# A change to a kernel

A Trainium2 kernel in Tile. Each change is traced through the code before it is run; then its result is given, and at the end why.

## The inputs

From the reference program:

~~~python
D_MODEL = 1024
BATCH = 1
SEQ = 256
DEPTH = 2
DEC_BATCH = 8
DEC_SEQ = 1
PAST_LEN = 1024
PAGE_SIZE = 128
F32 = jnp.float32
RET_HEADS = 4
RET_DK = 128
RET_DV = 128
RET_CHUNK = 128
ROPE_BASE = 10000.0
SSD_HEADS = 16
SSD_HEAD_DIM = 64
SSD_GROUPS = 2
SSD_STATE = 128
SSD_CONV = 4
SSD_CHUNK = 128
SSD_INNER = SSD_HEADS * SSD_HEAD_DIM
SSD_CONV_DIM = SSD_INNER + 2 * SSD_GROUPS * SSD_STATE
SWA_Q_HEADS = 8
SWA_KV_HEADS = 2
SWA_HEAD_DIM = 64
WINDOW = 128
SWA_QBLK = 128
N_BUCKETS = 32
BUCKET_MAX_DIST = 128
D_FF = ((8 * D_MODEL // 3 + 255) // 256) * 256
ALPHA = (2 * DEPTH) ** 0.25
BETA = (8 * DEPTH) ** -0.25
EPS = 1e-5
IN_SIZES = (RET_HEADS * RET_DK, RET_HEADS * RET_DK, RET_HEADS * RET_DV, RET_HEADS * RET_DV,
            SSD_INNER, SSD_CONV_DIM, SSD_HEADS,
            SWA_Q_HEADS * SWA_HEAD_DIM, SWA_KV_HEADS * SWA_HEAD_DIM, SWA_KV_HEADS * SWA_HEAD_DIM,
            3 * D_MODEL)
N_IN = sum(IN_SIZES)
~~~

The reference program's inputs, by name, type and shape:

~~~text
x_prompt: float32 [1, 256, 1024]
x_sample: float32 [8, 1, 1024]
state_ret: float32 [2, 8, 4, 128, 128]
state_ssm: float32 [2, 8, 16, 64, 128]
state_conv: float32 [2, 8, 3, 1536]
cache_swa_k: float32 [2, 8, 128, 2, 64]
cache_swa_v: float32 [2, 8, 128, 2, 64]
w_in: float32 [2, 1024, 8464]
conv_w: float32 [2, 4, 1536]
conv_b: float32 [2, 1536]
dt_bias: float32 [2, 16]
a_log: float32 [2, 16]
d_skip: float32 [2, 16]
ssd_norm_w: float32 [2, 1024]
sinks: float32 [2, 8]
rel_bias: float32 [32, 8]
w_br_ret: float32 [2, 512, 1024]
w_br_ssd: float32 [2, 1024, 1024]
w_br_swa: float32 [2, 512, 1024]
w_out: float32 [2, 1024, 1024]
ln1_g: float32 [2, 1024]
ln1_b: float32 [2, 1024]
ln2_g: float32 [2, 1024]
ln2_b: float32 [2, 1024]
w_ffn_gate: float32 [2, 1024, 2816]
w_ffn_up: float32 [2, 1024, 2816]
w_ffn_down: float32 [2, 2816, 1024]
~~~

## The kernel

This version passes the check below. Parts that the changes do not touch are left out, as marked.

~~~python
import math
from contextlib import ExitStack, nullcontext
import numpy as np
import concourse.bass as bass
import concourse.tile as tile
from concourse import mybir
from concourse._compat import with_exitstack
F32 = mybir.dt.float32
F32R = mybir.dt.float32r
AF = mybir.ActivationFunctionType
ALU = mybir.AluOpType
AX = mybir.AxisListType
PSUM = bass.MemoryType.PSUM
DRAM = bass.MemoryType.DRAM
D = 1024
DEPTH = 2
SEQ = 256
NS = 8
T = SEQ + NS
KB = D // 128
N_IN = 8464
D_FF = 2816
KF = D_FF // 128
ALPHA = (2 * DEPTH) ** 0.25
EPS = 1e-5
PAST = 1024
NEG = -1e30
RSCALE = 128**-0.5
WARM = 32
CONV = 1536
QR, KR, VR, GR, ZZ, XBC, DT, QC, KC, GATE = 0, 512, 1024, 1536, 2048, 3072, 4608, 4624, 5136, 5392
def _bucket(dist):
    n, mx = 32, 128
    e = n // 2
    df = np.maximum(dist, 1).astype(np.float32)
    large = e + (np.log(df / np.float32(e)) / np.float32(math.log(mx / e)) * np.float32(n - e)).astype(np.int32)
    return np.where(dist < e, dist, np.minimum(large, n - 1))
def _constants():
    secs = {}
    p = np.arange(128)
    secs["ident"] = np.eye(128)
    secs["ones"] = np.ones((128, 128))
    half = 64
    inv = (10000.0 ** (-np.arange(half) / half)).astype(np.float32)
    pos = np.concatenate([np.arange(SEQ), np.full(NS, PAST)]).astype(np.float32)
    ang = (pos[None, :] * inv[:, None]).astype(np.float32).astype(np.float64)
    cos, sin = np.cos(ang), np.sin(ang)
    cosf = np.concatenate([cos, cos], 0)
    sinf = np.concatenate([-sin, sin], 0)
    secs["cos"], secs["sin"] = cosf, sinf
    i = np.arange(256)
    c0 = (i[None, :] >= p[:, None]).astype(np.float64)
    secs["mask"] = np.concatenate([c0, c0[:, :128]], 1)
# ... lines 54 to 83 left out
    for k, v in secs.items():
        off[k] = (at, v.shape[1])
        at += v.shape[1]
        cols.append(v)
    return np.ascontiguousarray(np.concatenate(cols, 1).astype(np.float32)), off
_CST, _OFF = _constants()
LOG_GAMMA = [math.log(1.0 - 2.0 ** (-5.0 - h)) for h in range(4)]
class Kern:
    def __init__(self, ctx, tc, a):
        self.ctx, self.tc, self.nc, self.a = ctx, tc, tc.nc, a
        self.last, self.after, self.credit = {}, (), 0
        E = ctx.enter_context
        self.cp = E(tc.tile_pool(name="cp", bufs=1))
        self.xp = E(tc.tile_pool(name="xp", bufs=1))
        self.wp = E(tc.tile_pool(name="wp", bufs=4))
        self.wps, self.nstrip = [self.wp], 0
        self.hp = E(tc.tile_pool(name="hp", bufs=3))
        self.hps, self.nsplit = [self.hp], 0
        self.gp = E(tc.tile_pool(name="gp", bufs=4))
        self.psg = E(tc.tile_pool(name="psg", bufs=4, space=PSUM))
        self.psm = E(tc.tile_pool(name="psm", bufs=4, space=PSUM))
        self.dp = E(tc.tile_pool(name="dp", bufs=2, space=DRAM))
    def mm(self, out, lhsT, rhs, start=True, stop=True):
        return self.nc.tensor.matmul(out, lhsT, rhs, start=start, stop=stop).ins
    def tr(self, out, in_):
        k = in_.shape[0]
        self.nc.tensor.transpose(out, in_, self.c("ident")[:k, :k])
    def c(self, name):
        at, n = _OFF[name]
        return self.cst[:, at : at + n]
    def act(self, out, in_, func=AF.Copy, bias=None, scale=1.0, accum=None):
        kw = {}
        if bias is not None:
            kw["bias"] = bias
        if accum is not None:
            kw["accum_out"] = accum
        i = self.nc.scalar.activation(out=out, in_=in_, func=func, scale=scale, **kw)
        self.last[func] = i.ins
        return i.ins
    def tt(self, out, a, b, op):
        return self.nc.vector.tensor_tensor(out=out, in0=a, in1=b, op=op).ins
    def mul(self, out, a, b):
        self.tt(out, a, b, ALU.mult)
    def add(self, out, a, b):
        self.tt(out, a, b, ALU.add)
    def sub(self, out, a, b):
        self.tt(out, a, b, ALU.subtract)
    def stt(self, out, a, s, b, op0, op1):
        return self.nc.vector.scalar_tensor_tensor(out=out, in0=a, scalar=s, in1=b, op0=op0, op1=op1).ins
    def ts(self, out, a, s1, op0, s2=None, op1=None):
        kw = {"op1": op1} if op1 is not None else {}
        self.nc.vector.tensor_scalar(out=out, in0=a, scalar1=s1, scalar2=s2, op0=op0, **kw)
    def dma(self, out, in_):
        return self.nc.gpsimd.dma_start(out, in_).ins
    def ld(self, out, in_):
        return self.nc.gpsimd.dma_start(out, in_).ins
    def pm(self, name):
        return self.psm.tile([128, 512], F32, tag="m", name=name)
    def pg(self, name):
        return self.psg.tile([128, 512], F32, tag="g", name=name)
    def strip(self, pieces, shape, name):
        pool = self.wps[self.nstrip % len(self.wps)]
        self.nstrip += 1
        t = pool.tile([128, 2048], F32, tag="w", bufs=4 if pool is self.wp else 2, name=name)
        v = t[:, : int(np.prod(shape))]
        if len(shape) == 2:
            v = v.rearrange("p (k c) -> p k c", k=shape[0])
        else:
            v = v.rearrange("p (k g c) -> p k g c", k=shape[0], g=shape[1])
        for lo, hi, ap in pieces:
            if len(shape) == 2:
                self.nc.sync.dma_start(v[lo:hi], ap)
            else:
                for g in range(shape[1]):
                    self.nc.sync.dma_start(v[lo:hi, :, g], ap[:, :, g])
        return v
    def wsplit(self, raw, shape, into=None):
        n = int(np.prod(shape))
        if into is None:
            pool = self.hps[self.nsplit % len(self.hps)]
            self.nsplit += 1
            into = tuple(pool.tile([128, 1024], F32R, tag=t, bufs=3 if pool is self.hp else 1, name=t) for t in ("wh", "wl"))
        h, l = into
        spec = {2: "p (a b) -> p a b", 3: "p (a b c) -> p a b c"}[len(shape)]
        kw = dict(zip("abc", shape))
        kw.pop("abc"[len(shape) - 1])
        hv, lv = h[:, :n].rearrange(spec, **kw), l[:, :n].rearrange(spec, **kw)
        hf = h[:, :n].bitcast(F32).rearrange(spec, **kw)
        with self.tc.high_priority(200):
            self.act(hv, raw)
            self.sub(lv, raw, hf)
        if len(shape) == 3:
            hv = h[:, :n].rearrange("p (a b) -> p a b", a=shape[0])
            lv = l[:, :n].rearrange("p (a b) -> p a b", a=shape[0])
        return hv, lv
    def wsplits(self, raws, shape):
        n = int(np.prod(shape))
        t = [self.hp.tile([128, 1024], F32R, tag=t, bufs=3, name=t) for t in ("wh", "wl")]
        return [self.wsplit(r, shape, tuple(x[:, i * n : (i + 1) * n] for x in t)) for i, r in enumerate(raws)]
    def mm3(self, ps, wh, wl, xh, xl, first, last):
        self.mm(ps, wh, xh, first, False)
        self.mm(ps, wh, xl, False, False)
        self.mm(ps, wl, xh, False, last)
    def xsplit(self, h, l, src):
        self.act(h, src)
        self.sub(l, src, h.bitcast(F32))
    def gemm(self, w, x, ps, first=True, last=True):
        wh, wl = w
        n = len(x)
        for k in range(n):
            self.mm3(ps, wh[:, k], wl[:, k], x[k][0], x[k][1], first and k == 0, last and k == n - 1)
    def load_x(self):
        nc, a, cp = self.nc, self.a, self.cp
        keep = _OFF["onehot"][0]
        self.cst = cp.tile([128, keep], F32, name="cst")
        nc.sync.dma_start(self.cst[:, 0:256], a["cst"][:, 0:256])
        self.xb = [self.xp.tile([128, KB, T + 2], F32R, name=f"x{c}") for c in "hl"]
        self.xw = [tuple(t[:, k] for t in self.xb) for k in range(KB)]
        self.x = [(h[:, :T], lo[:, :T]) for h, lo in self.xw]
        xt = [self.T4("xt")[:, :D] for _ in range(2)]
        xs = self.T4("xts")[:NS, :D]
        nc.sync.dma_start(xt[0], a["x_prompt"][0, 0:128])
        nc.sync.dma_start(xt[1], a["x_prompt"][0, 128:256])
        nc.sync.dma_start(xs, a["x_sample"][:, 0])
        self.neg = cp.tile([128, 128], F32R, name="neg")
        nc.vector.memset(self.neg.bitcast(F32), -1.0 / 128)
        self.par = [None] * DEPTH
        ps = self.pg("ps_warm")
        for _ in range(WARM):
            self.mm(ps[:, :128], self.neg, self.neg)
        bias = self.bias_table()
        next(bias)
        self.queue.append(bias)
        for k in range(KB):
            ps = self.pm("ps_x")
            for c in range(2):
                self.tr(ps[:, c * 128 : (c + 1) * 128], xt[c][:, k * 128 : (k + 1) * 128])
            self.tr(ps[:, SEQ:T], xs[:, k * 128 : (k + 1) * 128])
            with self.tc.high_priority(400):
                self.xsplit(*self.x[k], ps[:, :T])
        self.pump(1)
        self.eps = cp.tile([128, 2], F32, name="eps")
        self.alpha = [cp.tile([128, 128], F32R, name=f"al{c}") for c in "hl"]
        h, lo = self.alpha
        self.act(h, self.c("ident"), scale=ALPHA)
        self.stt(lo, self.c("ident"), ALPHA, h.bitcast(F32), ALU.mult, ALU.subtract)
        nc.vector.memset(self.eps[:, 0:1], EPS)
        nc.vector.memset(self.eps[:, 1:2], 4.0 * EPS)
    def load_const(self):
        nc, a = self.nc, self.a
        keep = _OFF["onehot"][0]
        nc.sync.dma_start(self.cst[:, 256:], a["cst"][:, 256:keep])
    def params(self, l):
        nc, a, cp = self.nc, self.a, self.cp
        slot = self.T2("par_rows")
        rows = slot[:100, :128]
        q = self.ld
        q(rows[0:48], a["conv_w"][l].rearrange("t (b c) -> (t b) c", c=128))
        q(rows[48:60], a["conv_b"][l].rearrange("(b c) -> b c", c=128))
        for n, nm in enumerate(("ln1_g", "ln1_b", "ln2_g", "ln2_b", "ssd_norm_w")):
            q(rows[60 + 8 * n : 68 + 8 * n], a[nm][l].rearrange("(b c) -> b c", c=128))
        ps = self.pm("ps_par")
        self.tr(ps[:, :100], rows)
        t = cp.tile([128, 100], F32, name=f"par{l}")
        self.act(t[:, :60], ps[:, :60], scale=0.5)
        self.act(t[:, 60:], ps[:, 60:100])
        row = slot[:1, 128:184]
        for nm, o, n in (("dt_bias", 0, 16), ("a_log", 16, 16), ("d_skip", 32, 16), ("sinks", 48, 8)):
            q(row[:, o : o + n], a[nm][l : l + 1])
        ph = self.pm("ps_head")
        self.mm(ph[:, 0:56], self.c("ones")[0:1], row)
        hd = cp.tile([128, 16 + 16 + 8 + 8], F32, name=f"head{l}")
        self.act(hd[:, 0:16], ph[:, 0:16])
        self.act(hd[:, 16:32], ph[:, 16:32], AF.Exp)
        for s in range(2):
            P = slice(s * 64, s * 64 + 64)
            self.act(hd[P, 32:40], ph[P, 32 + s : 48 : 2])
        self.act(hd[:, 40:48], ph[:, 48:56])
        self.par[l] = (t, hd)
    def bias_table(self):
        nc, a = self.nc, self.a
        keep = _OFF["onehot"][0]
        cs0 = self.T2("cs0")[:, : _CST.shape[1] - keep]
        self.ld(cs0, a["cst"][:, keep:])
        oh, sel = cs0[:32, 0:129], cs0[:8, 129:257]
        rb = self.S([32, 8], "rb")
        self.ld(rb, a["rel_bias"])
        row = self.T2("brow")[:8, :385]
        nc.gpsimd.memset(row[:, :383], NEG)
        self.ld(row[:, 383:385], a["sinks"].rearrange("l h -> h l"))
        yield
        ps = self.pm("ps_rb")
        self.mm(ps[:8, :129], rb, oh)
        nc.vector.tensor_copy(out=row[:, 127:256], in_=ps[:8, :129])
        self.bias_s = self.cp.tile([128, 131], F32, name="bias_s")
        ps = self.pm("ps_bs")
        self.mm(ps[:, :129], sel, row[:, 127:256])
        self.mm(ps[:, 129:131], sel, row[:, 383:385])
        self.act(self.bias_s, ps[:, :131])
        once = self.dp.tile([8, 383], F32, name="bias_row")
        self.ld(once, row[:, :383])
        self.bias = self.dp.tile([8, 128, 383], F32, name="bias")
        for h in range(0, 8, 4):
            self.ld(self.bias[h : h + 4], once[h : h + 4].unsqueeze(1).to_broadcast([4, 128, 383]))
        yield
    def ln_start(self, l, which):
        self.lnp = self.par[l][0], 60 + 16 * which
        par, g0 = self.lnp
        gb = par[:, g0 : g0 + 16].rearrange("p (b k) -> p k b", b=2)
        h, lo = (t[:, :, T : T + 2] for t in self.xb)
        self.nc.vector.tensor_copy(out=h, in_=gb)
        self.sub(lo, gb, h.bitcast(F32))
        with self.tc.issue_after(self.last[AF.Tanh]):
            self.act(self.rs[:, 0:1], self.eps[:, 0:1], AF.Sqrt)
    def residual(self, m, ps, sums, final=False):
        z, (h, lo) = self.z, self.x[m]
        par, g0 = self.lnp
        if final and m == KB - 1:
            self.pstat = self.pg("ps_sum"), self.pm("ps_var")
            self.by_token(self.pstat[1], sums, stop=False)
            sq = self.gp.tile([128, T], F32, tag="t", name="sq")
            self.act(z[m], ps)
            self.act(sq, z[m], AF.Square)
            self.add(self.s1, self.s1, z[m])
            self.by_token(self.pstat[0], self.s1)
            self.by_token(self.pstat[1], sq, start=False)
            self.act(z[m], z[m], AF.Copy, scale=par[:, g0 + m : g0 + m + 1])
            return
        self.stt(z[m], h.bitcast(F32), ALPHA, ps, ALU.mult, ALU.add)
        self.stt(z[m], lo.bitcast(F32), ALPHA, z[m], ALU.mult, ALU.add)
        if m == 0:
            self.z0 = self.gp.tile([128, T], F32R, tag="z0", bufs=1, name="z0")
# ... lines 316 to 319 left out
            if final:
                self.s1 = self.gp.tile([128, T], F32, tag="s1", bufs=1, name="s1")
                self.act(self.s1, z[0])
        elif m == 1:
            if not final:
                self.s1 = self.gp.tile([128, T], F32, tag="s1", bufs=1, name="s1")
            self.add(self.s1, self.s1 if final else z[0], z[1])
        else:
            self.add(self.s1, self.s1, z[m])
        if sums is not None:
            sq = sums if m == 0 else self.gp.tile([128, T], F32, tag="t", name="sq")
# ... lines 331 to 333 left out
        else:
            if m == 0:
                self.pvar = self.pm("ps_var")
            sq = self.gp.tile([128, T], F32, tag="t", name="sq")
            self.act(sq, z[m], AF.Square)
            self.mm(self.pvar[:, :T], self.c("ones"), sq, m == 0, m == KB - 1)
        g = par[:, g0 + m : g0 + m + 1]
        if final:
            self.act(z[m], z[m], AF.Copy, scale=g)
        else:
            self.act(h, z[m], AF.Copy, scale=g)
            self.stt(lo, z[m], g, h.bitcast(F32), ALU.mult, ALU.subtract)
    def shift(self, ps, first=False):
        self.mm(ps, self.neg, self.z0, first, True)
    def ln_stats(self, sums=None):
        gp = self.gp
# ... lines 350 to 352 left out
        ps = self.pm("ps_mu")
        self.mu_mm = self.mm(ps[:, :T], self.c("ones"), self.s1)
        nmu = self.nmu = gp.tile([128, T], F32, tag="s1", bufs=1, name="nmu")
        r = self.rstd = gp.tile([128, T], F32, tag="z0", bufs=1, name="rstd")
        v = self.pvar[:, :T]
        self.act(r, ps[:, :T], AF.Square, scale=1.0 / D)
        self.act(nmu, ps[:, :T], scale=-1.0 / D)
        self.stt(v, v, 1.0 / D, r, ALU.mult, ALU.subtract)
        self.rsqrt(r, v, 1.0, 0)
        with self.tc.issue_after(self.last[AF.Sqrt]):
            self.act(self.rs[:, 0:1], self.eps[:, 0:1], AF.Tanh)
    def ln_finish(self):
        par, g0 = self.lnp
        for k0 in range(0, KB, 2):
            zb = self.zt[:, k0 * T : (k0 + 2) * T].rearrange("p (k t) -> p k t", k=2)
            self.add(zb, zb, self.nmu.unsqueeze(1).to_broadcast([128, 2, T]))
            split = k0 in (6,)
            if split:
                self.mul(zb, zb, self.rstd.unsqueeze(1).to_broadcast([128, 2, T]))
            for k in (k0, k0 + 1):
                z, (h, lo) = self.z[k], self.x[k]
                g, b = (par[:, o + k : o + k + 1] for o in (g0, g0 + 8))
                if split:
                    self.act(h, z, AF.Identity, bias=b, scale=g)
                    i = self.act(z, z, AF.Identity, bias=b, scale=g)
                else:
                    self.stt(z, z, g, self.rstd, ALU.mult, ALU.mult)
                    i = self.act(h, z, AF.Identity, bias=b)
                    j = self.stt(lo, z, b, h.bitcast(F32), ALU.add, ALU.subtract)
            if split:
                h, lo = (t[:, k0 : k0 + 2, :T] for t in self.xb)
                j = self.tt(lo, zb, h.bitcast(F32), ALU.subtract)
        self.normed = i, j
    def unnormed(self, w, after=True):
        ps = self.pg("ps_z")
        with self.tc.issue_after(self.mu_mm) if after else nullcontext():
            self.gemm(w, self.xw, ps[:, : T + 2])
        wc = self.gp.tile([128, 2], F32, tag="wc", bufs=4, name="wc")
        v = self.gp.tile([128, T], F32, tag="t", name="v")
        with self.tc.high_priority(200):
            self.act(wc, ps[:, T : T + 2])
            self.stt(v, self.nmu, wc[:, 0:1], ps[:, :T], ALU.mult, ALU.add)
            self.mul(v, v, self.rstd)
            self.act(v, v, AF.Identity, bias=wc[:, 1:2])
        return v
    def rsqrt(self, out, v, scale, eps):
        self.act(out, v, AF.Sqrt, bias=self.eps[:, eps : eps + 1], scale=scale)
        self.nc.vector.reciprocal(out=out, in_=out)
    def pump(self, n):
        self.credit = self.credit % 1 + n
        while self.credit >= 1 and self.queue:
            g = self.queue[0]
            try:
                with ExitStack() as es:
                    for i in self.after:
                        es.enter_context(self.tc.issue_after(i))
                    pri = {'ssd_decay': -100, 'ssd': -50, 'ret': 100, 'updates': -100}.get(g.__name__)
                    if pri:
                        es.enter_context(self.tc.high_priority(pri))
                    next(g)
            except StopIteration:
                self.queue.pop(0)
            self.credit -= 1
    def drain(self, g):
        while g in self.queue:
            self.pump(1)
    def layer(self, l):
        a, tc = self.a, self.tc
        self.rs = self.gp.tile([128, 8], F32, tag="rs", bufs=1, name="rs")
        self.queue = []
        with ExitStack() as es:
            self.mx = es.enter_context(tc.tile_pool(name=f"mx_{l}", bufs=1, reuse_waits="tile"))
            self.st = self.mx
            self.mixers(l)
        with ExitStack() as es:
            self.fp = es.enter_context(tc.tile_pool(name=f"fp_{l}", bufs=1, reuse_waits="tile"))
# ... lines 429 to 432 left out
    def slot(self, tag, cols, bufs, name, dt=F32):
        return self.mx.tile([128, cols], dt, tag=tag, bufs=bufs, name=name)
    def E8(self, name):
        return self.xp.tile([128, 8 * T], F32, tag="e8", bufs=2, name=name)
    def E4(self, name):
        return self.slot("e4", 4 * T, 3, name)
    def E2(self, name):
        return self.slot("e2", 2 * T, 1, name)
    def E1(self, name):
        return self.slot("e1", T, 4, name)
    def T8(self, name, dt=F32):
        return self.slot("t8", 8 * T, 3, name, dt)
    def T4(self, name):
        return self.slot("t4", 4 * T, 3, name)
    def T2(self, name):
        return self.slot("t2", 2 * T, 6, name)
    def T1(self, name):
        return self.slot("t1", T, 4, name)
    def ST(self, name):
        return self.slot("stg", 512, 2, name)
    def SI(self, name):
        return self.st.tile([128, 4 * T], F32, tag="in", bufs=2, name=name)
    def SO(self, name):
        return self.st.tile([128, 4 * T], F32, tag="out", bufs=2, name=name)
    def S(self, shape, name, tag=None):
        return self.mx.tile(shape, F32, tag=tag or name, bufs=1, name=name)
    def win(self, l, c0, n):
        return self.a["w_in"][l][:, c0 : c0 + n].rearrange("(k p) c -> p k c", p=128)
    def mixers(self, l):
        nc, a = self.nc, self.a
        ucol = lambda raw, u: raw[:, :, u * 128 : (u + 1) * 128]
        self.L = l
        def unit(raw, u):
            w = self.wsplit(ucol(raw, u), (8, 128))
            ps = self.pg("ps_u")
            self.gemm(w, self.x, ps[:, :T])
            return ps
        def halves(c0, n, name, pieces, shape):
            pss = [self.pg("ps_u") for _ in range(n)]
            for i in range(2):
                raw = self.strip([(0, 128, self.win(l, c0, n * 128)[:, 4 * i : 4 * i + 4])], (4, n * 128), name)
                for u in range(0, n, 2):
                    ws = self.wsplits([pieces(raw, u + v) for v in range(2)], shape)
                    if n == 2:
                        for k in range(4):
                            for v in range(2):
                                x = self.x[4 * i + k]
                                self.mm3(pss[v][:, :T], *(w[:, k] for w in ws[v]), *x, i + k == 0, i == 1 and k == 3)
                        continue
                    for v in range(2):
                        self.gemm(ws[v], self.x[4 * i : 4 * i + 4], pss[u + v][:, :T], i == 0, i == 1)
            return pss
        def units(c0, n, name, done, unnormed=False):
            for i in range(0, n, 2):
                raw = self.strip([(0, 128, self.win(l, c0 + i * 128, 256))], (8, 256), name)
                if unnormed:
                    for u in range(2):
                        done(i + u, self.unnormed(self.wsplit(ucol(raw, u), (8, 128)), u > 0))
                    continue
                for u in range(2):
                    ps = unit(raw, u)
                    with self.tc.high_priority(300):
                        done(i + u, ps)
                    self.pump(self.rate)
        self.rate = 1
        if l == 0:
            self.load_x()
# ... lines 500 to 504 left out
        if l == 0:
            for u, ps in enumerate(halves(KC, 2, "w_kv", ucol, (4, 128))):
                put_kv(u, ps)
            head = lambda raw, t: raw.rearrange("p k (g t d) -> p k g t d", g=2, t=4)[:, :, :, t]
            pss = halves(QC, 4, "w_qc", head, (4, 2, 64))
            self.params(0)
            for t, ps in enumerate(pss):
                put_qc(t, ps)
                self.pump(1)
        else:
            units(KC, 2, "w_kv", put_kv, True)
        for i in range(2 if l else 0):
            raw = self.strip(
                [(0, 128, wq[:, :, :, i * 128 : (i + 1) * 128])],
                (8, 2, 128),
                "w_qc",
            )
            for u in range(2):
                put_qc(2 * i + u, self.unnormed(self.wsplit(raw[:, :, :, u * 64 : (u + 1) * 64], (8, 2, 64))))
                self.pump(1)
        swa = self.swa(l)
        self.queue.append(swa)
        rd = self.S([128, 8, 16], "w_dt", "lgs")
        self.ld(rd, self.win(l, DT, 16))
        self.conv_prep(l)
        if l == 0:
# ... lines 531 to 535 left out
        if l > 0:
            with self.tc.high_priority(100):
                self.ln_finish()
        units(VR + 256, 2, "w_v", lambda u, ps: put(u + 2, ps))
# ... lines 540 to 545 left out
        wd = self.hp.tile([128, 1024], F32R, tag="wh", name="wd")
# ... lines 547 to 549 left out
        self.act(wd3[:, :, 0:16], rd)
        self.sub(wd3[:, :, 16:32], rd, wdf[:, :, 0:16])
        ps = self.pg("ps_dt")
        for k in range(KB):
            self.mm(ps[:, :T], wd3[:, k], self.x[k][0], k == 0, False)
            self.mm(ps[:, :T], wd3[:, k], self.x[k][1], False, k == KB - 1)
        dtf = self.S([32, T], "dtf")
        self.act(dtf, ps[:32, :T])
# ... lines 558 to 567 left out
        self.mix = None
        ws = a["w_br_swa"][l].rearrange("(g t d) c -> g d t c", g=2, d=64)
        half = lambda w, s: w[:, :, s * 512 : s * 512 + 512]
        self.branch(l, 2, 4, [lambda s: [(0, 64, half(ws[0], s)), (64, 128, half(ws[1], s))]], [swa], lambda: self.chl)
        self.rate = 2
        wr = a["w_br_ret"][l].rearrange("(k p) c -> p k c", p=128)
        def br(s, between=None):
            self.branch(l, 0, 4, [lambda s: [(0, 128, half(wr, s))]], [ret], lambda: self.rhl, (s,), between)
        def gate_y(m, ps):
            zt = self.E1("zt")
            self.silu2(zt, ps[:, :T])
            xm = xs[:, m * T : (m + 1) * T]
            self.mul(xm, xm, zt)
        def finish(g):
            for m in range(4 * g, 4 * g + 4, 2):
                while self.heads < 2 * m + 4:
                    self.pump(1)
                units(ZZ + m * 128, 2, "w_z", lambda u, ps: gate_y(m + u, ps))
            norm = self.ssd_norm(l, g)
            self.queue.append(norm)
            return norm
# ... lines 589 to 600 left out
        self.zt = zt
        self.z = [zt[:, m * T : (m + 1) * T] for m in range(KB)]
        mx = []
        for m in range(KB):
            h, lo = mh[:, m * T : (m + 1) * T], ml[:, m * T : (m + 1) * T]
            self.act(h, mix[m], scale=0.5)
            self.stt(lo, mix[m], 0.5, h.bitcast(F32), ALU.mult, ALU.subtract)
            mx.append((h, lo))
        self.ln_start(l, 0)
        wo = a["w_out"][l].rearrange("(k p) c -> p k c", p=128)
        for s in range(4):
            raw = self.strip([(0, 128, wo[:, :, s * 256 : s * 256 + 256])], (8, 256), "w_o")
            for u in range(2):
                w = self.wsplit(ucol(raw, u), (8, 128))
                ps = self.pg("ps_o")
                m = 2 * s + u
# ... lines 617 to 623 left out
    def branch(self, l, gi, kk, loads, gens, hl, parts=(0, 1), between=None):
        first = self.mix is None
        if first:
            mt = self.E8("mix")
            self.mix = [mt[:, m * T : (m + 1) * T] for m in range(KB)]
        per, n = 8 // kk, len(loads)
        for s in parts:
            ths, pss = [], {}
            for i in range(2):
                graw = self.strip([(0, 128, self.win(l, GATE + gi * 1024 + (2 * s + i) * 256, 256))], (8, 256), "w_gate")
                for u in range(2):
# ... lines 635 to 637 left out
                    th = self.gp.tile([128, T], F32, tag="th", bufs=5, name="th")
# ... lines 639 to 643 left out
            for g, (load, gen) in enumerate(zip(loads, gens)):
# ... lines 645 to 647 left out
                for u in range(0, 4, per):
                    w = self.wsplit(wraw[:, :, u * 128 : (u + per) * 128], (kk, per * 128))
                    for v in range(u, u + per):
# ... lines 651 to 659 left out
                        else:
                            t = self.gp.tile([128, T], F32, tag="t", name="brt")
# ... lines 662 to 664 left out
    def silu2(self, out, ps):
        th = self.gp.tile([128, T], F32, tag="t", name="th2")
        self.act(th, ps, AF.Tanh, scale=0.5)
        self.stt(out, th, 1.0, ps, ALU.add, ALU.mult)
    def rope(self, out, ps):
        sw, t = self.E1("sw"), self.E1("rt")
        self.act(sw[0:64], ps[64:128, :T])
        self.act(sw[64:128], ps[0:64, :T])
        self.mul(t, ps[:, :T], self.c("cos"))
        self.mul(sw, sw, self.c("sin"))
        self.add(out, t, sw)
# ... lines 676 to 679 left out
        ps = self.pm("ps_conv")
# ... lines 681 to 694 left out
    def conv(self, l, m, ps, out):
        par = self.par[l][0]
        acc, th = self.E1("cacc"), self.E1("cth")
        self.act(acc, ps[:, :T], AF.Identity, bias=par[:, 48 + m : 49 + m], scale=par[:, 36 + m : 37 + m])
        self.act(self.craw[:, :, m], ps[:, 253:256])
        self.act(self.craws[:, :, m], ps[:, 256:264])
        for s in range(1, 4):
            w = par[:, (3 - s) * 12 + m : (3 - s) * 12 + m + 1]
            self.stt(acc[:, s:256], ps[:, 0 : 256 - s], w, acc[:, s:256], ALU.mult, ALU.add)
        self.add(acc[:, 256:264], acc[:, 256:264], self.spre[:, m])
        self.act(th, acc, AF.Tanh)
        self.stt(out, th, 1.0, acc, ALU.add, ALU.mult)
    def ssd_decay(self, l, dtf):
# ... lines 708 to 710 left out
        ps = self.pm("ps_dt")
# ... lines 712 to 738 left out
        ps = self.pm("ps_cs")
# ... lines 740 to 750 left out
        ps = self.pm("ps_cst")
# ... lines 752 to 754 left out
        scr = self.dp.tile([32, 128], F32, tag="scr_cs", name="scr_cs")
# ... lines 756 to 759 left out
        ps = self.pm("ps_pk")
# ... lines 761 to 769 left out
        dd = self.dd = self.gp.tile([128, 2, 8, NS], F32, tag="dd", bufs=1, name="dd")
# ... lines 771 to 773 left out
    def ssd(self, l):
# ... lines 775 to 778 left out
        B = lambda g: bc[:, g * T : (g + 1) * T]
        C = lambda g: bc[:, (2 + g) * T : (3 + g) * T]
        dt, dw, ncs, ce, scr = self.decay
        dd = self.dd
        ps = self.pm("ps_craw")
# ... lines 784 to 791 left out
        xd = self.xd = self.gp.tile([128, 8, NS], F32, tag="xd", bufs=1, name="xd")
        self.mul(xd, xs3[:, :, SEQ:T], dd[:, 0])
        yield
        ps = self.pm("ps_bct")
# ... lines 796 to 799 left out
        scb = self.scb = self.dp.tile([NS, 512], F32, tag="scr_bc", name="scr_bc")
# ... lines 801 to 804 left out
        ps = self.pm("ps_cbs")
# ... lines 806 to 808 left out
        ps = self.pm("ps_bt")
# ... lines 810 to 821 left out
        for s in range(2):
            xw = self.T4("xw")
            for c in range(2):
# ... lines 825 to 827 left out
                for dst, o, w in ((xdt, c * 1024 + s * 512, dt), (xw, c * 512, dw)):
                    self.mul(
                        dst[:, o : o + 512].rearrange("p (h d) -> p h d", h=8),
                        ps.rearrange("p (h d) -> p h d", h=8),
                        w[:, c * 16 + s * 8 : c * 16 + s * 8 + 8].unsqueeze(2).to_broadcast([128, 8, 64]),
                    )
                yield
# ... lines 835 to 854 left out
        def load_state(b):
            s0, bb = self.SI("s0")[:, :1024], self.T1("cb")[:, :256]
            self.ld(
                s0.rearrange("p (m n) -> p m n", m=8),
                a["state_ssm"][l, b].rearrange("(m two) p n -> (two p) m n", two=2),
            )
            self.ld(bb, scb[b, 256:512].partition_broadcast(128))
            loaded.append((s0, bb))
        def load_sums(h):
            csb = self.T2("csb")
            for c in range(2):
                self.ld(
                    csb[:, c * 256 : (c + 1) * 256],
                    scr[c * 16 + h : c * 16 + h + 2].rearrange("h i -> (h i)").partition_broadcast(128),
                )
            return csb
        load_state(0)
        nxt = load_sums(0)
        for h in range(16):
# ... lines 874 to 878 left out
            if h % 2 == 0:
                py, ws = self.pm("ps_y"), []
            r, L = self.T1("r"), self.T2("L")
            c0 = csb[:, hh * 128 : hh * 128 + 128]
            c1 = csb[:, 256 + hh * 128 : 256 + hh * 128 + 128]
            self.act(r[:, 0:128], c0, AF.Relu, bias=ncs[:, h : h + 1])
            self.act(r[:, 128:256], c1, AF.Relu, bias=ncs[:, 16 + h : 17 + h])
            self.act(L[:, 128:256], c1, AF.Exp, bias=ce[:, h : h + 1], scale=-1.0)
            L3 = L[:, :384].rearrange("p (b i) -> p b i", b=3)
            self.act(L3[:, 0:3:2], r[:, :256].rearrange("p (b i) -> p b i", b=2), AF.Exp, scale=-1.0)
            self.mul(L[:, :384], L[:, :384], cbm[:, g * 384 : (g + 1) * 384])
            ws.append(L)
            if h % 2:
                for c, n in ((0, 0), (1, 128)):
                    for s in range(2):
                        o, x0 = s * 64, c * 1024 + (h - 1 + s) * 64
                        w = ws[s][:, 256:384] if c else ws[s][:, 0:256]
                        self.mm(py[o : o + 64, n:256], xdt[:, x0 : x0 + 64], w, c == 0, c == 1)
                m = h // 2
# ... lines 898 to 918 left out
            if h == 7:
                self.mul(ycol, ycol, dd[:, 1])
                for g in range(2):
                    self.mul(
                        xcb[:, 4 * g : 4 * g + 4],
                        xd[:, 4 * g : 4 * g + 4],
                        cbs[:, g].unsqueeze(1).to_broadcast([128, 4, NS]),
                    )
                self.add(ycol, ycol, xcb)
# ... lines 928 to 933 left out
    def ssd_norm(self, l, g):
# ... lines 935 to 939 left out
        for m in range(4 * g, 4 * g + 4):
# ... lines 941 to 943 left out
            if acc is None:
                acc = sq
            else:
                self.add(acc, acc, sq)
        ps = self.pm("ps_rms")
# ... lines 949 to 952 left out
        for m in range(4 * g, 4 * g + 4):
            xm = xs[:, m * T : (m + 1) * T]
            self.stt(xm, xm, par[:, 92 + m : 93 + m], r, ALU.mult, ALU.mult)
            h, lo = (yt[:, (o + m % 4) * T : (o + m % 4 + 1) * T] for o in (0, 4))
            self.xsplit(h, lo, xm)
            self.yhl.append((h, lo))
            if m % 2:
                yield
    def swa(self, l):
# ... lines 962 to 967 left out
        ps = self.pm("ps_ct")
        self.tr(ps[:, 0:128], vT[:, 0:128])
        self.tr(ps[:, 128:256], vT[:, 128:256])
        self.tr(ps[:, 256:384], kT[:, 128:256])
        self.act(tok[:, :384], ps[:, :384])
        ps = self.pm("ps_cts")
        self.tr(ps[:NS, 0:128], kT[:, SEQ:T])
        self.tr(ps[:NS, 128:256], vT[:, SEQ:T])
        kvs = self.S([NS, 256], "kvs")
        self.act(kvs, ps[:NS, :256])
        for src, dst, new, o in ((256, "o_k_p", "o_k_s", 0), (128, "o_v_p", "o_v_s", 128)):
            self.dma(a[dst][l, 0].rearrange("w g d -> w (g d)"), tok[:, src : src + 128])
            self.dma(a[new][l][:, 127].rearrange("b g d -> b (g d)"), kvs[:, o : o + 128])
        yield
        h4 = self.T8("chl", F32R)
        ch = h4[:, : 4 * T].rearrange("p (t n) -> p t n", t=4)
        cl = h4[:, 4 * T :].rearrange("p (t n) -> p t n", t=4)
        self.chl = [(ch[:, t], cl[:, t]) for t in range(4)]
        pos = [self.pm("ps_po0"), self.pm("ps_po1")]
        lgs, dens = [], []
        biases = []
        for half in range(2):
            lgs.append(self.T8("lg")[:, :1536])
            bias = self.T4("bias_t")[:, :1024].rearrange("p (h j) -> p h j", h=4)
            o = self.bias.offset + half * 4 * 128 * 383 + 127
            self.ld(bias, bass.AP(tensor=self.bias.tensor, offset=o, ap=[[382, 128], [128 * 383, 4], [1, 256]]))
            biases.append(bias)
        for t in range(4):
            pss = [self.pm("ps_sc") for _ in range(2)]
            for j, n in ((0, 128), (128, 256)):
                for half in range(2):
                    P = slice(half * 64, half * 64 + 64)
                    self.mm(pss[half][:, j : j + n], qc3[P, t, j : j + 128], kT[P, 0:n])
            o = t * 384
            for ps, lg, bias in zip(pss, lgs, biases):
                self.stt(lg[:, o : o + 128], ps[:, :128], 0.125, bias[:, t, 128:256], ALU.mult, ALU.add)
                self.stt(lg[:, o + 128 : o + 384], ps[:, 128:384], 0.125, bias[:, t], ALU.mult, ALU.add)
            yield
        for half in range(2):
            lg = lgs[half]
            mx = self.S([128, 4, 3], f"mx{half}")
            nm = self.S([128, 4, 2], f"nm{half}")
            den = self.S([128, 4, 2], f"den{half}")
            dens.append(den)
            es = self.S([128, 4, 2], f"es{half}")
            sk = sinks[:, half * 4 : half * 4 + 4]
            nc.vector.tensor_reduce(
                out=mx.rearrange("p t c -> p (t c)"), in_=lg.rearrange("p (c j) -> p c j", j=128), axis=AX.X, op=ALU.max
            )
            self.tt(nm[:, :, 0], mx[:, :, 0], sk, ALU.max)
            self.tt(nm[:, :, 1], mx[:, :, 1], mx[:, :, 2], ALU.max)
            self.tt(nm[:, :, 1], nm[:, :, 1], sk, ALU.max)
            self.sub(es, sk.unsqueeze(2).to_broadcast([128, 4, 2]), nm)
            self.ts(nm, nm, -1.0, ALU.mult)
            self.act(es, es, AF.Exp)
            for t in range(4):
                o = t * 384
                self.act(lg[:, o : o + 128], lg[:, o : o + 128], AF.Exp, bias=nm[:, t, 0:1], accum=den[:, t, 0:1])
                self.act(lg[:, o + 128 : o + 384], lg[:, o + 128 : o + 384], AF.Exp, bias=nm[:, t, 1:2], accum=den[:, t, 1:2])
            self.add(den, den, es)
            nc.vector.reciprocal(out=den, in_=den)
            yield
            P = slice(half * 64, half * 64 + 64)
            lq = lg.rearrange("p (t j) -> p t j", t=4)
            self.mul(lq[:, :, 0:128], lq[:, :, 0:128], den[:, :, 0:1].to_broadcast([128, 4, 128]))
            self.mul(lq[:, :, 128:384], lq[:, :, 128:384], den[:, :, 1:2].to_broadcast([128, 4, 256]))
            yield
            pT = []
# ... lines 1036 to 1046 left out
        for c in range(2):
            pv = pos[c].rearrange("p (t i) -> p t i", t=4)
            s = slice(c * 128, (c + 1) * 128)
            self.act(ch[:, :, s], pv)
            self.sub(cl[:, :, s], pv, ch[:, :, s].bitcast(F32))
        yield
        kc, vc, KT = self.T4("kcache"), self.T4("vcache"), self.T4("KT")
        kc3 = kc[:, :1024].rearrange("p (b n) -> p b n", b=8)
        vc3 = vc[:, :1024].rearrange("p (b n) -> p b n", b=8)
        KT3 = KT[:, :1024].rearrange("p (b n) -> p b n", b=8)
        self.kv_ld = self.ld(kc3, a["cache_swa_k"][l].rearrange("b w g d -> w b (g d)"))
        self.ld(vc3, a["cache_swa_v"][l].rearrange("b w g d -> w b (g d)"))
        for s in range(2):
            ps = self.pm("ps_KT")
# ... lines 1061 to 1068 left out
        for k in range(2):
            s = slice(4 * k, 4 * k + 4)
            for half in range(2):
                P = slice(half * 64, half * 64 + 64)
# ... lines 1073 to 1076 left out
            self.mul(
                qn.rearrange("p (j c) -> p j c", j=4)[:, :, 8 * k : 8 * k + 8],
                qz3[:, s, 8 * k : 8 * k + 8],
                kT[:, SEQ + 4 * k : SEQ + 4 * k + 4].unsqueeze(2).to_broadcast([128, 4, 8]),
            )
        ps = self.pm("ps_ss")
        for b in range(NS):
            P = slice(b % 4 * 32, b % 4 * 32 + 32)
# ... lines 1085 to 1090 left out
        sk = self.bias_s[:, 129 + l : 130 + l]
        self.tt(st[:, 0:1], st[:, 0:1], sk, ALU.max)
        self.sub(st[:, 1:2], sk, st[:, 0:1])
        self.ts(st[:, 0:1], st[:, 0:1], -1.0, ALU.mult)
        self.act(st[:, 1:2], st[:, 1:2], AF.Exp)
        self.act(lg, lg, AF.Exp, bias=st[:, 0:1], accum=st[:, 2:3])
        self.add(st[:, 2:3], st[:, 2:3], st[:, 1:2])
        nc.vector.reciprocal(out=st[:, 2:3], in_=st[:, 2:3])
        self.ts(lg, lg, st[:, 2:3], ALU.mult)
        yield
        ps = self.pm("ps_pp")
# ... lines 1102 to 1112 left out
        ps = self.pm("ps_so")
        self.mm(ps[:, 0:128], ndt, kvs[:, 128:256], True, False)
        for b in range(NS):
            P = slice(b % 4 * 32, b % 4 * 32 + 32)
# ... lines 1117 to 1122 left out
        for half in range(2):
            P = slice(half * 64, half * 64 + 64)
            src = heads[P, half * 4 : half * 4 + 4, 0:2]
            hv, lv = (x[P, :, SEQ:T].rearrange("p t (k j) -> p t k j", k=2) for x in (ch, cl))
            self.act(hv, src)
            self.sub(lv, src, hv.bitcast(F32))
        yield
    def ret(self, l):
# ... lines 1131 to 1135 left out
        for c in range(2):
# ... lines 1137 to 1141 left out
            self.mul(
                kd[:, c * 512 : (c + 1) * 512].rearrange("p (h d) -> p h d", h=4),
                ps2.rearrange("p (h d) -> p h d", h=4),
                self.c("kdec")[:, c * 4 : c * 4 + 4].unsqueeze(2).to_broadcast([128, 4, 128]),
            )
            yield
        ps = self.pm("ps_vs")
# ... lines 1149 to 1152 left out
        scv = self.scv = self.dp.tile([NS, 512], F32, tag="scr_v", name="scr_v")
        self.ld(scv, vs)
        ps = self.pm("ps_rs")
# ... lines 1156 to 1165 left out
        def load_state(h):
            s0 = self.SI("rs0")[:, :1024]
            with self.tc.issue_after(self.kv_ld):
                self.ld(s0.rearrange("p (b v) -> p b v", b=8), a["state_ret"][l][:, h].rearrange("b k v -> k b v"))
            loaded.append(s0)
# ... lines 1171 to 1190 left out
        for h in range(4):
# ... lines 1192 to 1194 left out
            for b in range(NS):
                t = h * 8 + b
                P = slice(b % 4 * 32, b % 4 * 32 + 32)
# ... lines 1198 to 1204 left out
        self.ks = self.gp.tile([128, 32], F32, tag="ks", bufs=1, name="ks")
# ... lines 1206 to 1208 left out
        ps = self.pm("ps_qkv")
# ... lines 1210 to 1229 left out
        half = self.eps[:, 1:2]
# ... lines 1231 to 1261 left out
        yield
    def caches(self, l, after):
        a = self.a
        with self.tc.issue_after(after):
            self.dma(a["o_conv_s"][l][:, 0:2], a["state_conv"][l][:, 1:3])
            for src, dst in (("cache_swa_k", "o_k_s"), ("cache_swa_v", "o_v_s")):
                self.dma(a[dst][l][:, 0:127], a[src][l][:, 1:128])
    def updates(self, l):
        a, dd, xd, scv = self.a, self.dd, self.xd, self.scv
        def load(i):
            s0 = self.SI("s0")[:, :1024]
            bb = self.fp.tile([128, 1024], F32, tag="vb", bufs=2, name="vb")
# ... lines 1274 to 1316 left out
    def ffn(self, l):
# ... lines 1318 to 1320 left out
        hh = [self.fp.tile([128, T], F32R, name=f"fh{l}_{f}") for f in range(KF)]
        hl = [self.fp.tile([128, T], F32R, name=f"fl{l}_{f}") for f in range(KF)]
        self.queue.append(self.updates(l))
        for s in range(0, KF, 2):
# ... lines 1325 to 1327 left out
            for u in range(2):
# ... lines 1329 to 1340 left out
                t = self.fp.tile([128, T], F32, tag="ft", bufs=4, name="ft")
# ... lines 1342 to 1352 left out
        sums = self.fp.tile([128, T], F32, name="sums")
# ... lines 1354 to 1358 left out
        for s in range(2):
# ... lines 1360 to 1362 left out
            if s == 1 and final:
                gm, br = self.fp.tile([128, 1024], F32, tag="vb", bufs=2, name="gm"), self.SI("br")[:, :D]
                bs = self.fp.tile([128, 256], F32, name="bs")
# ... lines 1366 to 1389 left out
        self.after = ()
# ... lines 1391 to 1394 left out
    def turn(self, m):
# ... lines 1396 to 1402 left out
        for k in (4, 5, 6) if m == 6 else (m,):
# ... lines 1404 to 1413 left out
            self.mm(self.pys[P, q], z[:, T - 32 : T], self.c("ident"), k % 2 == 0, False)
    def by_token(self, out, src, start=True, stop=True):
        w = self.c("ones")[:, 0:1]
        for c in range(2):
            with self.tc.issue_after(i) if c else nullcontext():
                i = self.mm(out[:, c : c + 1], src[:, c * 128 : (c + 1) * 128], w, start and c == 0, False)
        with self.tc.issue_after(i):
            for j in range(4):
                self.mm(out[j * 32 : j * 32 + 32, 2:3], src[:, T - 32 : T], w, False, stop)
    def output(self, sums, gm, br, bs):
        a, nc = self.a, self.nc
        ps, pq = self.pstat
# ... lines 1426 to 1432 left out
        st = self.fp.tile([128, 3, 3], F32, name="stat")
# ... lines 1434 to 1452 left out
@with_exitstack
def hybrid_trunk(ctx: ExitStack, tc: tile.TileContext, a):
    k = Kern(ctx, tc, a)
    for l in range(DEPTH):
        k.layer(l)
_INS = [
# ... lines 1459 to 1463 left out
_OUTS = [
# ... lines 1465 to 1470 left out
def kernel(**inputs):
# ... lines 1472 to 1480 left out
    for name, v in given.items():
        v = _np.ascontiguousarray(v)
        arrays[f"in_{name}_dram"] = v
        args[name] = nc.dram_tensor(f"in_{name}_dram", v.shape, _mybir.dt.from_np(v.dtype), kind="ExternalInput").ap()
    for i, (name, shape) in enumerate(_OUTS):
        args[name] = nc.dram_tensor(f"out_{i}_dram", shape, _mybir.dt.float32, kind="ExternalOutput").ap()
# ... lines 1487 to 1491 left out
~~~

## The check

Each version is built for the chip and then run in the instruction-level simulator with its race detector on. The run must end, and the outputs must be finite and agree with the reference within bounds. A version can fail by a data race, a semaphore race, a deadlock, NaN or inf, wrong values, a read of memory that it has not written, or a refusal by the build. The simulator fills memory that was never written with NaN and refuses most reads of bytes that still belong to an earlier tile. Tile gives a tile its slot at its first write; tiles of one tag take their slots in the order in which the code first writes them, while other ready work may be reordered; a deadlock over slots is found when the kernel is built.

## Change 1, to the kernel above

~~~diff
--- before.py
+++ after.py
@@ -26,7 +26,7 @@
 PAST = 1024
 NEG = -1e30
 RSCALE = 128**-0.5
-WARM = 32
+WARM = 9
 CONV = 1536
 QR, KR, VR, GR, ZZ, XBC, DT, QC, KC, GATE = 0, 512, 1024, 1536, 2048, 3072, 4608, 4624, 5136, 5392
 def _bucket(dist):
@@ -185,8 +185,7 @@
         self.mm(ps, wh, xl, False, False)
         self.mm(ps, wl, xh, False, last)
     def xsplit(self, h, l, src):
-        self.act(h, src)
-        self.sub(l, src, h.bitcast(F32))
+        return self.act(h, src), self.tt(l, src, h.bitcast(F32), ALU.subtract)
     def gemm(self, w, x, ps, first=True, last=True):
         wh, wl = w
         n = len(x)
@@ -210,18 +209,19 @@
         self.par = [None] * DEPTH
         ps = self.pg("ps_warm")
         for _ in range(WARM):
-            self.mm(ps[:, :128], self.neg, self.neg)
+            self.mm(ps.rearrange("p (a b) -> p a b", a=4), self.neg, self.neg.unsqueeze(1).to_broadcast([128, 4, 128]))
         bias = self.bias_table()
         next(bias)
         self.queue.append(bias)
         for k in range(KB):
+            if k == KB - 1:
+                self.pump(1)
             ps = self.pm("ps_x")
             for c in range(2):
                 self.tr(ps[:, c * 128 : (c + 1) * 128], xt[c][:, k * 128 : (k + 1) * 128])
             self.tr(ps[:, SEQ:T], xs[:, k * 128 : (k + 1) * 128])
             with self.tc.high_priority(400):
-                self.xsplit(*self.x[k], ps[:, :T])
-        self.pump(1)
+                self.after = self.xsplit(*self.x[k], ps[:, :T]) if k < 4 else self.after
         self.eps = cp.tile([128, 2], F32, name="eps")
         self.alpha = [cp.tile([128, 128], F32R, name=f"al{c}") for c in "hl"]
         h, lo = self.alpha
@@ -275,16 +275,17 @@
         ps = self.pm("ps_rb")
         self.mm(ps[:8, :129], rb, oh)
         nc.vector.tensor_copy(out=row[:, 127:256], in_=ps[:8, :129])
+        once = self.dp.tile([8, 383], F32, name="bias_row")
+        self.ld(once, row[:, :383])
+        self.bias = [self.dp.tile([4, 128, 383], F32, name=f"bias{h}") for h in range(2)]
+        for h in range(2):
+            self.ld(self.bias[h], once[4 * h : 4 * h + 4].unsqueeze(1).to_broadcast([4, 128, 383]))
+        yield
         self.bias_s = self.cp.tile([128, 131], F32, name="bias_s")
         ps = self.pm("ps_bs")
         self.mm(ps[:, :129], sel, row[:, 127:256])
         self.mm(ps[:, 129:131], sel, row[:, 383:385])
         self.act(self.bias_s, ps[:, :131])
-        once = self.dp.tile([8, 383], F32, name="bias_row")
-        self.ld(once, row[:, :383])
-        self.bias = self.dp.tile([8, 128, 383], F32, name="bias")
-        for h in range(0, 8, 4):
-            self.ld(self.bias[h : h + 4], once[h : h + 4].unsqueeze(1).to_broadcast([4, 128, 383]))
         yield
     def ln_start(self, l, which):
         self.lnp = self.par[l][0], 60 + 16 * which
@@ -472,7 +473,11 @@
             for i in range(2):
                 raw = self.strip([(0, 128, self.win(l, c0, n * 128)[:, 4 * i : 4 * i + 4])], (4, n * 128), name)
                 for u in range(0, n, 2):
-                    ws = self.wsplits([pieces(raw, u + v) for v in range(2)], shape)
+                    with ExitStack() as es:
+                        for j in self.after:
+                            es.enter_context(self.tc.issue_after(j))
+                        ws = self.wsplits([pieces(raw, u + v) for v in range(2)], shape)
+                    self.after = ()
                     if n == 2:
                         for k in range(4):
                             for v in range(2):
@@ -989,8 +994,8 @@
         for half in range(2):
             lgs.append(self.T8("lg")[:, :1536])
             bias = self.T4("bias_t")[:, :1024].rearrange("p (h j) -> p h j", h=4)
-            o = self.bias.offset + half * 4 * 128 * 383 + 127
-            self.ld(bias, bass.AP(tensor=self.bias.tensor, offset=o, ap=[[382, 128], [128 * 383, 4], [1, 256]]))
+            b = self.bias[half]
+            self.ld(bias, bass.AP(tensor=b.tensor, offset=b.offset + 127, ap=[[382, 128], [128 * 383, 4], [1, 256]]))
             biases.append(bias)
         for t in range(4):
             pss = [self.pm("ps_sc") for _ in range(2)]
~~~

### Trace

1. The diff, hunk by hunk.
 - `WARM` goes from 32 to 9.
 - `xsplit` returns the pair (ACT instruction, VectorE instruction), using `tt(..., ALU.subtract)` in place of `sub`.
 - The warm matmul output becomes all of `ps_warm` seen as [128, 4, 128]; its moving operand becomes `neg` broadcast to [128, 4, 128].
 - In `load_x`, `pump(1)` moves to the head of trip k = 7, and the `xsplit` call becomes part of a conditional assignment to `self.after`.
 - In `bias_table`, the DRAM bias is now two [4, 128, 383] tiles, filled before a new `yield`; `bias_s` (cp) comes after it.
 - In `halves`, `wsplits` is traced under `issue_after` for each entry of `self.after`, which is then cleared.
 - In `swa`, the hand-built AP reads `self.bias[half]` at offset 127.

2. Warm matmuls. Is the wider output legal? 4 * 128 = 512 fp32 columns = 2048 bytes, exactly one bank; the Trainium skill's PSUM page gives one bank per matmul output as the limit. The moving operand is [128 partitions] with a step-0 dim of 4 and 128 contiguous elements. Its partitions still come from dim 0, and F32R is unchanged. `neg` is fully written by `nc.vector.memset(self.neg.bitcast(F32), -1.0 / 128)` before the loop. Each of the 9 calls has `start=True`, so nothing accumulates on stale data. This closes.

3. `xsplit` as a function. `act` ends with `return i.ins` and `tt` returns `.ins`, so the pair is valid for `issue_after`. `sub` was `tt` with `ALU.subtract`, so the arithmetic is the same when it is called. Other callers, such as `self.xsplit(h, lo, xm)` in `ssd_norm`, discard the value.

4. The `load_x` loop by hand. The new line is `self.after = self.xsplit(*self.x[k], ps[:, :T]) if k < 4 else self.after`. Python binds it as `self.after = (xsplit(...) if k < 4 else self.after)`, and only the chosen arm is evaluated.
 - k = 0: three transposes fill `ps[:, 0:264]`; k < 4 holds; `xsplit` writes `x[0]` h and lo.
 - k = 3: the same for `x[3]`; `self.after` is that pair.
 - k = 4: the transposes fill the bank; k < 4 is false; the right side is `self.after`, and no call to `xsplit` happens.
 - k = 7: `pump(1)`, transposes, again no call.
 So `xb[..][:, 4:8, :T]` receives no write here. The question is whether another line supplies it.

5. Writers of `self.x[4..7]` before first use. `self.xb` is allocated in this function with shape [128, 8, 266], F32R; `self.x` is a list of views of it. The old loop wrote all eight k. Elsewhere, `ln_start` writes only columns T:T+2. `residual` and `ln_finish` write h and lo, but they belong to the norm stages, and `residual` itself reads `h.bitcast(F32)` before rewriting it. None of these comes before the layer 0 projections. Lines 500 to 504 are left out and are not guessed at; the old loop already performed this fill, and the diff adds no replacement for it.

6. First reader. In layer 0, `halves(KC, 2, "w_kv", ucol, (4, 128))` runs with n = 2. At i = 0 it uses `x = self.x[4 * i + k]` for 0..3, all written. At i = 1, k = 0 it takes `self.x[4]` and calls `mm3`, whose first line is `self.mm(ps, wh, xh, first, False)` with xh = `x[4][0]`, 264 columns on 128 partitions. Those bytes have no writer. `xp` is opened near the start with bufs=1, so no earlier kernel data supplies a value; the simulator holds NaN there. All four k of the second half, for both K and V, do this. The read occurs on every schedule, since no writer exists to be ordered.

7. Pump order. At k = 7, `credit` is 0 % 1 + 1 = 1, and the queue holds `bias` already advanced past its first yield. One `next` runs `ps_rb`, the copy and the DRAM loads. Its edges go to the k = 3 pair, traced earlier, so they point forward. The first `pump(1)` after `put_qc` runs the `bias_s` segment and the second pops the generator; both precede `swa = self.swa(l)`. `bias_s` therefore has its writer traced before its reader.

8. PSUM tag m has 4 slots. The order is ps_x 0..6, ps_rb, ps_x 7, then ps_par, ps_head, ps_bs. ps_rb is the eighth tile and can reuse an early ps_x slot; its matmul needs only `rb` and `cs0`, both loads. Tiles 4..7 now have only PE writers and can be released after them. No cycle appears.

9. Tag t2 has 6 slots. `cs0` and `brow` now live past `par_rows`, which makes three printed holders. The put functions are left out, and their slots are not guessed at.

10. Bias DRAM. Each tile has 4 * 128 * 383 = 196096 elements. The largest index read is 127 + 127 * 382 + 3 * 128 * 383 + 255 = 195968, which is inside. Per row p the start is 127 - p within a 383-wide row, from 127 down to 0, and the end is at most 382. Each half is filled from `once[4 * h : 4 * h + 4]`, matching heads 0..3 and 4..7. The two names are two tags of `dp`, with one tile each. This holds.

11. `halves` edges. The first `wsplits` waits in issue order behind the k = 3 split on ACT and VectorE. That split needs the x loads and transposes, not the weights, so no cycle forms. `self.after = ()` clears the list at once.

12. Weighing. The bias, pump and edge changes hold on the printed lines. The conditional in `load_x` removes four of eight fills of x, and the K/V projection reads them unconditionally. The forecast is a read of never-written SBUF at the second half of `w_kv`; NaN in the outputs would be the same fault seen later.

Verdict before the run: it reads memory that it has not written, or goes out of bounds (chance of passing: 3 in 100).

### Result

The version read memory that it had not written, or went out of bounds.

~~~text
RuntimeError: Attempt to read data for sbuf tensor xh_84 (id: 8) accessed memory that's uninitialized
~~~

## Trying a fix

Steps 4 to 6 found this fault: the conditional skips `xsplit` for k = 4..7, so columns of `xh` that `mm3` reads from `self.x[4]` on have no writer. The message names `xh`, the first tile of `self.xb`. The repair must split every k and keep only the pair of k = 3.

~~~diff
--- before.py
+++ after.py
@@ -222,5 +222,7 @@
             self.tr(ps[:, SEQ:T], xs[:, k * 128 : (k + 1) * 128])
             with self.tc.high_priority(400):
-                self.after = self.xsplit(*self.x[k], ps[:, :T]) if k < 4 else self.after
+                split = self.xsplit(*self.x[k], ps[:, :T])
+            if k < 4:
+                self.after = split
         self.eps = cp.tile([128, 2], F32, name="eps")
         self.alpha = [cp.tile([128, 128], F32R, name=f"al{c}") for c in "hl"]
~~~

All eight k are written again, so both halves of `w_kv` read defined bytes, and `self.after` still holds the k = 3 pair at the pump and at the first `wsplits`. No tile is added. What remains is the order round `pump(1)` at k = 7: three holders of tag t2 are printed, and the uses in the left-out put functions are unknown. The edges all point to earlier instructions, so a pass is likely. Chance of passing: 88 in 100.

The patched version passed the check.

The run confirms that splitting blocks 4 to 7 again removes the fault; the patched version was not run on a chip. The patch cures the fault and gives up nothing of the change: the k = 3 pair is still what `pump(1)` at k = 7 issues after, with no added order. That it also reaches the first `wsplits`, as the forecast says, rests on the left-out lines 500 to 504. No hunk was tested alone.

## Why change 1 failed

The deciding rule, a read by a plain matmul needs an earlier write, comes from the message and the check. Before the change the loop called `self.xsplit(*self.x[k], ps[:, :T])` as a statement of its own, so every trip filled its block whatever became of the result. A chip would be harmed too (not run): by the code, half of the 1024-deep contraction would use whatever SBUF held instead of the input.

The trace in hindsight. The cause was reached: step 4 decided it by evaluating the conditional at k = 0, 3, 4 and 7, and step 6 found the first reader. Both hold. Recounted: 4 * 128 = 512 columns fill a 2048-byte bank; each bias tile has 196096 elements and the largest index is 195968; `ps_rb` is the eighth tag m tile. Step 5 could not see the omitted lines after `load_x`; the result settles that they do not fill all of the missing blocks before the read. Step 9 left the t2 slots partly open; the patched version passes with the same `bias_table`, which settles that doubt for the build and the simulator. No second fault showed.

To carry over. When a change starts to capture the return value of a call that also writes data, and puts a condition on the capture, check whether the call itself still runs on every trip, and list the readers of each skipped block.
